# A change to a kernel

A Trainium2 kernel in raw Bass. Each change is traced through the code before it is run; then its result is given, and at the end why.

## The inputs

From the reference program:

~~~python
D_MODEL = 1024
BATCH = 1
SEQ = 2048
DEPTH = 1
DEC_BATCH = 8
DEC_SEQ = 4
PAST_LEN = 4096
PAGE_SIZE = 128
HEAD_DIM = 64
A_HEADS = 4
A_KV_HEADS = 2
A_WINDOW = 128
B_HEADS = 6
B_PATTERNS = ((128, 1), (512, 4), (2048, 16))
B_WINDOW_MAX = 2048
C_HEADS = 6
DECAY_LORA = 64
AAA_LORA = 64
GATE_LORA = 128
D_FF = 4 * D_MODEL
Q_BLOCK = 128
RMS_EPS = 1e-5
GN_EPS = 64e-5
A_Q = A_HEADS * HEAD_DIM
A_KV = A_KV_HEADS * HEAD_DIM
B_W = B_HEADS * HEAD_DIM
C_W = C_HEADS * HEAD_DIM
C_PROJ = 3 * C_W + DECAY_LORA + AAA_LORA + GATE_LORA
IN_COLS = A_Q + 2 * A_KV + 3 * B_W + C_PROJ
MIX_W = A_Q + B_W + C_W
IN_SPLITS = (A_Q, A_Q + A_KV, A_Q + 2 * A_KV, A_Q + 2 * A_KV + B_W,
             A_Q + 2 * A_KV + 2 * B_W, A_Q + 2 * A_KV + 3 * B_W)
C_SPLITS = (C_W, 2 * C_W, 3 * C_W, 3 * C_W + DECAY_LORA, 3 * C_W + DECAY_LORA + AAA_LORA)
kernel_name = 'hybrid_swa_sink_dilated_rwkv7_step'
~~~

The reference program's inputs, by name, type and shape:

~~~text
x_prompt: float32 [1, 2048, 1024]
x_sample: float32 [8, 4, 1024]
cache_a_k: float32 [1, 8, 128, 2, 64]
cache_a_v: float32 [1, 8, 128, 2, 64]
cache_b_k: float32 [1, 8, 2048, 6, 64]
cache_b_v: float32 [1, 8, 2048, 6, 64]
state_c_wkv: float32 [1, 8, 6, 64, 64]
state_c_shift: float32 [1, 8, 1408]
norm1_g: float32 [1, 1024]
norm2_g: float32 [1, 1024]
w_in: float32 [1, 1024, 3072]
w_out: float32 [1, 1024, 1024]
a_sink: float32 [1, 4]
c_mu: float32 [1, 1408]
c_w0: float32 [1, 384]
c_w2: float32 [1, 64, 384]
c_a0: float32 [1, 384]
c_a2: float32 [1, 64, 384]
c_g2: float32 [1, 128, 384]
c_k_k: float32 [1, 384]
c_k_a: float32 [1, 384]
c_r_k: float32 [1, 6, 64]
c_ln_w: float32 [1, 384]
c_ln_b: float32 [1, 384]
mlp_up: float32 [1, 1024, 4096]
mlp_down: float32 [1, 4096, 1024]
final_norm_g: float32 [1024]
~~~

## The kernel

This version passes the check below. Parts that the changes do not touch are left out, as marked.

~~~python
from collections import namedtuple
from contextlib import ExitStack
import numpy as np
import concourse.bass as bass
from concourse import mybir
F32 = mybir.dt.float32
F32R = mybir.dt.float32r
ACT = mybir.ActivationFunctionType
ALU = mybir.AluOpType
AX = mybir.AxisListType
P = 128
D = 1024
KC = D // P
SEQ, NB, NQ = 2048, 8, 4
# ... lines 15 to 47 left out
def keep_busy(pe, out, weights, moving, n):
    for _ in range(n):
        pe.matmul(out, weights, moving, start=True, stop=True)
# ... lines 51 to 54 left out
KH = KC // 2
# ... lines 56 to 67 left out
def project(nc, outer, xT, xtok, g1, ones, ident, w_fm, w_v, projT, vtok):
    with ExitStack() as ctx:
# ... lines 70 to 103 left out
        bank = [s.ps(n_(f"bank{i}"), [P, 512]) for i in range(8)]
# ... lines 105 to 147 left out
        both = lambda c: rows[:, 0:KC * 2 * CHUNKS[c][1]].rearrange("p (k t) -> p k t", k=KC)
        spare = lambda of, at, n, k: of[:, at:at + k * NC].rearrange("p (k t) -> p k t", k=k)[:, :, 0:n]
# ... lines 150 to 160 left out
        def split(ap, parts):
            at = [0]
            for part in parts:
                at.append(at[-1] + part.shape[1])
            return [ap[:, k0:k1, :] for k0, k1 in zip(at, at[1:])]
# ... lines 166 to 168 left out
        def _(sp):
# ... lines 170 to 185 left out
            def load_wa(q):
                if q == 2:
                    sp.wait_ge(v_done, NT)
                elif q >= 3:
# ... lines 190 to 243 left out
        def _(pe):
# ... lines 245 to 301 left out
            keep_busy(pe, bank[7][:, :], w_hi(NPQ - 1, 0)[:, 0, :], hh[:, 0:512], 15)
        @block.scalar
        def _(act):
# ... lines 305 to 334 left out
            def high_a(q):
# ... lines 336 to 338 left out
                elif q >= 2:
# ... lines 340 to 344 left out
            def high_h(c, i):
# ... lines 346 to 352 left out
                elif j >= T1:
# ... lines 354 to 371 left out
            for t in range(NT):
# ... lines 373 to 382 left out
                for i in {10: [0], 11: [1], 12: [2, 3], 13: [4], 14: [5], 15: [6]}.get(t, []):
# ... lines 384 to 403 left out
        def _(dve):
# ... lines 405 to 457 left out
            def sums(q, first=0, last=4):
                a21, a11, a12, a22 = (wslot(wa[q % 3][0], i) for i in range(4))
                s1, s2, s3, s4 = (wslot(ws[q % 2][0], i) for i in range(4))
                if first == 0:
# ... lines 462 to 464 left out
                    elif q >= 2:
# ... lines 466 to 515 left out
            for t in range(NT):
# ... lines 517 to 527 left out
                for k in {7: [0, 1, 2], 8: [3, 4, 5], 9: [6, 7]}.get(t, []):
                    norm(0, k)
                for i in {10: [0, 1], 11: [2, 3]}.get(t, []):
                    mix(0, i)
                for i in {11: [0], 12: [1], 13: [2, 3], 14: [4], 15: [5], 16: [6]}.get(t, []):
                    low_h(0, i)
            for q in range(NPQ):
# ... lines 535 to 542 left out
                elif q:
# ... lines 544 to 550 left out
                if c + 1 < len(CHUNKS):
                    for k in {2: [0, 1, 2], 3: [3, 4, 5], 4: [6, 7]}.get(i, []):
# ... lines 553 to 584 left out
def prompt_attention(nc, outer, projT, vtok, mask_w, mask_0, sinks, ident, mixT, shared):
# ... lines 586 to 603 left out
    with ExitStack() as ctx:
# ... lines 605 to 735 left out
        def _(pool):
# ... lines 737 to 749 left out
            def fill(n):
                pool.wait_ge(inverted, n + 1)
                if n >= DW:
                    pool.wait_ge(spread, (n - DW) // 2 + 1)
                pool.tensor_scalar(diag[:, n % DW, :], idt[:, :], rec[:, n % 8:n % 8 + 1], None,
                                   ALU.mult).then_inc(diagonal, 1)
# ... lines 756 to 758 left out
            for m in range(NM):
                u, t = tiles[m]
                for h in range(2):
                    fill(2 * m + h)
# ... lines 763 to 765 left out
        def _(pe):
            def score(m):
# ... lines 768 to 775 left out
                elif t == (NCL if u == 0 else 0):
# ... lines 777 to 799 left out
            def turn(m, i):
                u, t = tiles[m]
                at = turn_before[m] + i
# ... lines 803 to 805 left out
                if at >= 2:
                    if at % 2 == 0:
                        pe.wait_ge(v_copied, by_dve(at - 1))
                    else:
                        pe.wait_ge(s_copied, by_act(at - 1))
# ... lines 811 to 813 left out
                for h in heads:
                    for c in chunks:
                        n = 2 * m + h
                        tr = pe.transpose(tbank[at % 2][:, j, :], prob[n % PW][:, 1 + c * P:1 + (c + 1) * P], idt[:, :])
                        j += 1
                tr.then_inc(turned, 1)
            def copied(at):
                if at % 2 == 0:
                    pe.wait_ge(v_copied, by_dve(at + 1))
                else:
                    pe.wait_ge(s_copied, by_act(at + 1))
# ... lines 825 to 860 left out
            keep_busy(pe, tbank[0][:, 0, :], diag[:, 0, :], diag[:, 0, :], 12)
# ... lines 862 to 876 left out
            keep_busy(pe, tbank[0][:, 0, :], idt[:, :], idt[:, :], 12)
        def turn_copy(m, i, engine):
            u, t = tiles[m]
            at = turn_before[m] + i
# ... lines 881 to 883 left out
            engine.wait_ge(turned, at + 1)
            if kind == "near":
                if m >= NPN:
                    engine.wait_ge(near_used, m - NPN + 1)
                return (ptn[:, m % NPN, :, 0:nn, :],
                        tbank[at % 2][:, 0:2 * nn, :].rearrange("p (h j) q -> p h j q", h=2))
            if t % NCL == 0 and sup >= 2:
                wait_super(engine, sup - 2)
            if nh == 1:
                return (ptf[sup % 2][:, heads[0], 0:f, :, t % NCL, :],
                        tbank[at % 2][:, 0:f, :].rearrange("p j (g i) -> p j g i", g=NCL))
            if f == 1:
                return (ptf[sup % 2][:, :, 0, :, t % NCL, :],
                        tbank[at % 2][:, 0:2, :].rearrange("p h (g i) -> p h g i", g=NCL))
            return (ptf[sup % 2][:, :, 0:f, :, t % NCL, :],
                    tbank[at % 2][:, 0:2 * f, :].rearrange("p (h j) (g i) -> p h j g i", h=2, g=NCL))
        @block.scalar
        def _(act):
# ... lines 902 to 912 left out
            def copy_turn(m, i):
                at = turn_before[m] + i
                if at % 2 == 0:
# ... lines 916 to 935 left out
        def _(dve):
# ... lines 937 to 970 left out
            def copy_turn(m, i):
                at = turn_before[m] + i
                if at % 2:
# ... lines 974 to 1018 left out
    both = np.arange(2 * P)[None, :]
# ... lines 1020 to 1045 left out
class SampleAttention:
# ... lines 1047 to 1068 left out
        self.bank = s.ps("p3_bank", [P, 512])
# ... lines 1070 to 1131 left out
    def tensor(self, pe, slot):
        strip = lambda j: slice(STRIP * j, STRIP * (j + 1))
        def turn(chunks):
            for at, c0, w in chunks:
                tr = pe.transpose(self.bank[0:w, P * at:P * (at + 1)], self.row[:, c0:c0 + w], self.idt[:, :])
# ... lines 1137 to 1194 left out
    def scores_step(self, pe, n, job, i):
# ... lines 1196 to 1200 left out
        elif n:
# ... lines 1202 to 1338 left out
    mb = np.concatenate([offset_b(2048 + qn - sample_order()[None, :NKC])] + [own(g, offset_b(qn - qk)) for g in range(2)], 1)
    ma = np.concatenate([offset_a(A_WIN + qn - np.arange(A_WIN)[None, :])] + [own(g, offset_a(qn - qk)) for g in range(2)], 1)
    mb[head >= 6], ma[head >= 4] = 0.0, 0.0
    return mb.astype(np.float32), ma.astype(np.float32)
NP3 = 3
NZ = 11
GN_EPS = 64e-5
DECAY = float(np.exp(-0.5))
class Steps:
    def __init__(self, sem):
        self.sem, self.number, self.count, self.rehearse = sem, {}, 0, True
    def done(self, instruction, name, seg):
        self.count += 1
        if self.rehearse:
            self.number[name, seg] = self.count
        else:
            assert self.number[name, seg] == self.count, (name, seg)
            instruction.then_inc(self.sem, 1)
    def wait(self, eng, name, seg):
        if not isinstance(eng, Rehearsal) and (name, seg) in self.number:
            eng.wait_ge(self.sem, self.number[name, seg])
class Rehearsal:
    def __getattr__(self, name):
        return lambda *a, **k: self
def rwkv(nc, outer, tag, sample, src, shared, early, mixT, col0, state_out, side=None, ahead=None, stale=None):
    nb, nq = (NB, NQ) if sample else (1, 256)
    W = nb * nq
    C = NS if sample else 64
    nseg = 1 if sample else SEQ // W
    nch = W // C
    nc_ = 1 if sample else 2
    ngr = nch // nc_
    U = nc_ * NP3
    levels = [2] if sample else [2, 4, 8, 16, 32]
    parts = [slice(0, C), slice(HD, HD + C)] if sample else [slice(0, P)]
    half = lambda h: slice(HD * h, HD * h + HD)
    rows = lambda h: slice(HD * h, HD * h + C)
    with ExitStack() as ctx:
        s = Scope(nc, ctx, outer)
        n_ = lambda x: f"{tag}_{x}"
        z = s.sb(n_("z"), [P, NZ, nb, nq + 1]) if sample else shared.z
        th = s.sb(n_("th"), [P, W])
        sg = s.sb(n_("sg"), [P, W])
        big = lambda x: s.sb(n_(x), [P, NP3, W])
        several = lambda x, n: [big(f"{x}{i}") for i in range(n)]
        NPAR = 1 if sample else 2
        lw, av, kk, tA, tB, cs, Dp, Di, kp, yc = map(
            big, ("lw", "av", "kk", "tA", "tB", "cs", "Dp", "Di", "kp", "yc"))
        De_, be_, ka_, bv_, y_ = (several(x, NPAR) for x in ("De", "be", "ka", "bv", "y"))
        gg_ = several("gg", 1 if sample else 3)
        zs_ = [s.sb(n_(f"zs{i}"), [P, NZ, W]) for i in range(NPAR)]
        ar_ = [s.sb(n_(f"ar{i}"), [P, NP3, nch, 2, C]) for i in range(NPAR)]
        am = s.sb(n_("am"), [P, NP3, NB, C]) if sample else None
        vm = s.sb(n_("vm"), [P, NP3, NB, HD]) if sample else None
        um = s.sb(n_("um"), [P, NP3, NB, HD]) if sample else None
        par, omka, hka, hbias, w2, g2 = shared.par, shared.omka, shared.hka, shared.hbias, shared.w2, shared.g2
        hones, hmean, rko, id64, cc = shared.hones, shared.hmean, shared.rko, shared.id64, shared.cc
        hsum, hback = shared.hsum, shared.hback
        own_ = early if sample else shared
        mAB, mT1, mM1, idU, mL, scm = own_.mAB, own_.mT1, own_.mM1, own_.idU, own_.mL, own_.scm
        sh0, znew, rm = (early.sh0, early.znew, early.rm) if sample else (None, None, None)
        ksum = s.sb(n_("ksum"), [96, W])
        vsum = s.sb(n_("vsum"), [96, W])
        GA = s.sb(n_("GA"), [P, 2, nc_, NP3, 2, C])
        GB = s.sb(n_("GB"), [P, 2, nc_, NP3, 2, C])
        Tm = s.sb(n_("Tm"), [P, U, C])
        Tt = s.sb(n_("Tt"), [P, 2, U, C])
        Ys = s.sb(n_("Ys"), [P, U, C])
        ML = s.sb(n_("ML"), [P, len(levels), U, C])
        tok = s.sb(n_("tok"), [P, 2, 3, U, HD])
        rh = s.sb(n_("rh"), [P, NP3, HD])
        uu = s.sb(n_("uu"), [P, NP3, HD])
        NS0 = 1 if sample else 2
        S0 = early.S0 if sample else s.sb(n_("S0"), [P, NS0, NP3, nb, HD])
        S1 = s.sb(n_("S1"), [P, NP3, nb, HD])
        q = [s.ps(n_(f"q{i}"), [P, 512]) for i in range(6 if sample else 5)]
        pbanks = s.ps(n_("pb"), [P, 4, 256])
        pb = pbanks[:, 0:NP3, 0:W]
        c_in, z_in = own_.c_in, own_.z_in
        n_consts = own_.n_consts
        stored = s.sem(n_("stored"))
        V = Steps(s.sem(n_("vector_step")))
        S = Steps(s.sem(n_("scalar_step")))
        E = Steps(s.sem(n_("tensor_step")))
        G = Steps(s.sem(n_("pool_step")))
        zeroed = s.sem(n_("zeroed"))
        MU, W0, A0, KK, KA, LNW, LNB, RK = 0, 11, 14, 17, 20, 23, 26, 29
        pv = lambda base, p, sl=slice(0, P): par[sl, base + p:base + p + 1]
        bank = lambda i, n, w: q[i][:, 0:n * w].rearrange("p (u w) -> p u w", u=n)
        packed = lambda i, sl: q[i][sl, 0:U * C].rearrange("p (u w) -> p u w", u=U)
        many = lambda ap, n: ap.unsqueeze(1).broadcast_to([ap.shape[0], n, *ap.shape[1:]])
        y_bank = lambda sl, p, c0, n: q[5][sl, p * C + c0:p * C + c0 + n]
        hops = [] if sample else [(c, k) for c in range(nc_) for k in ("rhs", "u", "y")]
        LL = len(levels)
        PIECES = 10
        last_c = nc_ - 1
        def walk(levels_of, hop, prepare, finish, special, extra):
            for i in range(PIECES + 1):
                prepare(0, i)
            for G_ in range(nseg * ngr + 1):
                seg, g = divmod(G_, ngr)
                before_ = divmod(G_ - 1, ngr)
                left = [(*before_, c, k) for c, k in hops] if G_ else []
                def between(left=left):
                    if left:
                        hop(*left.pop(0))
                def after(l, seg=seg, g=g):
                    i = g * LL + l
                    if i == PIECES - 1 and seg + 1 < nseg:
                        prepare(seg + 1, i)
                    if seg:
                        finish(seg - 1, i)
                    if seg + 1 < nseg:
                        prepare(seg + 1, i if i < PIECES - 1 else PIECES)
                    extra(seg * PIECES + i)
                if seg < nseg:
                    levels_of(seg, g, between, after)
                while left:
                    hop(*left.pop(0))
            special()
            for i in range(PIECES):
# ... lines 1460 to 1465 stand in the diff
                for p, h in some:
# ... lines 1467 to 1472 stand in the diff
                    p, h = queries.pop(0)
# ... lines 1474 to 1479 stand in the diff
                    name, t_, p, h = updates.pop(0)
                    if (p, h) == (0, 0):
                        W_(V, name, 0)
                    rows_by = (vm if name == "vm" else um)[rows(h), p].rearrange("p b v -> p (b v)")
                    mm = e.matmul(q[p][half(h), 0:NB * HD], tok[rows(h), 0, t_, p, :], rows_by,
# ... lines 1485 to 1493 stand in the diff
                    W_(S, "tanh", seg); W_(V, "bv", seg - 1); W_(V, "yn", seg - 3)
                    for p in range(NP3):
                        mm = e.matmul(pb[:, p, :], w2[0:64, p * P:(p + 1) * P], th[0:64, :], start=True, stop=True)
                    E.done(mm, "w_pre", seg)
                if i == 2:
                    W_(S, "lw", seg)
                    for p in range(NP3):
                        mm = e.matmul(pb[:, p, :], w2[64:128, p * P:(p + 1) * P], zs[64:128, 9, :], start=True, stop=True)
                    E.done(mm, "a_pre", seg)
                if i == 3:
                    W_(S, "av", seg); W_(G, "sgate", seg)
                    for p in range(NP3):
                        mm = e.matmul(pb[:, p, :], g2[:, p * P:(p + 1) * P], sg[:, :], start=True, stop=True)
                    E.done(mm, "g_pre", seg)
                if i == 4:
                    W_(S, "gg", seg); W_(V, "kk2", seg)
                    for p in range(NP3):
                        mm = e.matmul(pb[32 * p:32 * p + 32, 0, :], hsum[:, :], tB[:, p, :], start=True, stop=True)
                    E.done(mm, "kksum", seg)
                if i == 5 and sample:
                    W_(V, "rho", seg)
                    state_queries(2)
                if i == 7:
                    W_(V, "sinv", seg); W_(S, "sd", seg - 2); W_(V, "yc", seg - 2)
                    for p in range(NP3):
                        mm = e.matmul(pb[:, p, :], hback[:, p, :], ksum[:, :],
                                      start=True, stop=True)
                    E.done(mm, "kback", seg)
                if i == 9:
                    W_(V, "kkn", seg); W_(V, "rkp", seg); W_(V, "yn", seg - 2)
                    for p in range(NP3):
                        mm = e.matmul(pb[:, p, :], rko[:, p, :], tA[:, p, :], start=True, stop=True)
                    E.done(mm, "bonus", seg)
# ... lines 1527 to 1536 stand in the diff
                    for p in range(NP3):
                        mm = e.matmul(pb[:, p, :], hmean[:, :], y_[seg % NPAR][:, p, :], start=True, stop=True)
                    E.done(mm, "mean", seg)
                    update(1)
                if i == 7:
                    W_(S, "ysq", seg); W_(V, "yc", seg)
                    for p in range(NP3):
                        mm = e.matmul(pb[32 * p:32 * p + 32, 0, :], hsum[:, :], tB[:, p, :], start=True, stop=True)
                    E.done(mm, "var", seg)
                    update(1)
                if i == 8:
                    W_(V, "rsd", seg); W_(V, "kkn", seg + 2)
                    for p in range(NP3):
                        mm = e.matmul(pb[:, p, :], hback[:, p, :], vsum[:, :],
                                      start=True, stop=True)
# ... lines 1552 to 1558 stand in the diff
                gc = g * nc_ + c
                pc, ps = previous(gc, seg)
                pg = (seg * ngr + g) % 2
                ar = ar_[seg % NPAR]
                if k == "rhs":
                    W_(V, ("state", pc), ps); W_(S, ("y", pc), ps)
                    if seg == 0 and gc == 0:
                        e.wait_ge(zeroed, 2)
                    for p, h in heads(NP3):
                        o = q[3][rows(h), p * HD:(p + 1) * HD]
                        e.matmul(o, ar[half(h), p, gc, 0, :], S0[half(h), gc % 2, p, 0, :], start=True, stop=False)
# ... lines 1570 to 1581 stand in the diff
                        o = q[4][half(h), p * HD:(p + 1) * HD]
                        e.matmul(o, tok[rows(h), pg, 0, c * NP3 + p, :], uu[rows(h), p, :], start=True, stop=False)
                        mm = e.matmul(o, tok[rows(h), pg, 1, c * NP3 + p, :], tok[rows(h), pg, 2, c * NP3 + p, :],
                                      start=False, stop=True)
                    E.done(mm, ("s", gc), seg)
                    for p, h in heads(NP3):
                        o = q[3][half(h), p * C:(p + 1) * C]
                        e.matmul(o, S0[half(h), gc % 2, p, 0, :], ar[half(h), p, gc, 1, :], start=True, stop=False)
                        e.matmul(o, uu[rows(h), p, :], GA[rows(h), pg, c, p, 1, :], start=False, stop=False)
                        mm = e.matmul(o, tok[rows(h), pg, 2, c * NP3 + p, :], GB[rows(h), pg, c, p, 1, :],
                                      start=False, stop=True)
                    E.done(mm, ("y", gc), seg)
            def levels_of(seg, g, between, after):
                pg = (seg * ngr + g) % 2
                pgr, pse = (g - 1, seg) if g else (ngr - 1, seg - 1)
                ar, be, ka, zs = (x[seg % NPAR] for x in (ar_, be_, ka_, zs_))
                for name in ("rho", "alpha", "beta", "kappa"):
                    W_(V, name, seg)
                for c in range(nc_):
                    gc = g * nc_ + c
                    if c:
                        W_(V, ("gab", gc - 1), seg)
                    else:
                        W_(V, ("tt", pgr, LL - 1), pse); W_(V, ("t", pgr, LL - 2), pse)
                        W_(S, ("ys", pgr, LL - 1), pse)
                    for b, x in ((0, be), (1, ka)):
                        for p, h in heads(NP3):
# ... lines 1609 to 1614 stand in the diff
                                u, gc1 = c1 * NP3 + p, g * nc_ + c1
                                mm = e.matmul(q[2][rows(h), u * C:(u + 1) * C], ar[half(h), p, gc1, 0, :],
                                              be[half(h), p, gc1 * C:(gc1 + 1) * C], start=True, stop=True)
                        E.done(mm, ("m", g), seg)
                if sample:
                    state_queries(1)
                for i, x in enumerate((be, ka, zs)):
                    if i == 0:
                        W_(V, ("T1", g), seg)
                    else:
                        W_(V, ("gab", g * nc_ + last_c), seg)
                    b = (2, 0, 1)[i]
                    for c1 in range(nc_):
                        for p, h in heads(NP3):
                            u = c1 * NP3 + p
# ... lines 1630 to 1635 stand in the diff
                units = [(c * NP3 + p, h) for c in range(nc_) for p, h in heads(NP3)]
                col = lambda u: slice(u * C, (u + 1) * C)
                for l in range(LL):
                    if l:
                        W_(V, ("t", g, l - 1), seg)
                    else:
                        W_(S, ("tok", g, 1), seg); W_(G, ("tt2", g), seg); W_(V, ("T2", g), seg)
                    W_(G, ("ml", g, l), seg)
# ... lines 1644 to 1649 stand in the diff
                        W_(V, ("tt", g, l - 1), seg)
                    if l == 0:
                        W_(S, ("tok", g, 2), seg); W_(S, ("tok", g, 0), seg)
                    if l < LL - 1:
                        for u, h in units:
                            mm = e.matmul(q[1][rows(h), col(u)], Tt[rows(h), pg, u, :], Ys[rows(h), u, :],
                                          start=True, stop=True)
                        E.done(mm, ("dt", g, l), seg)
                    for u, h in units:
# ... lines 1659 to 1664 stand in the diff
                    return
                W_(S, ("tok", 0, 2), 0); W_(V, ("gab", 0), 0)
                state_queries(2)
                state_rows(heads(NP3)[1:])
                for p, h in heads(NP3):
# ... lines 1670 to 1686 stand in the diff
            walk(levels_of, hop, prepare, finish, special, extra)
        def scalar_walk(e):
            W_ = lambda st, name, seg: st.wait(e, name, seg)
            cols_ = lambda ap, c: ap[:, c * NP3:(c + 1) * NP3]
            def prepare(seg, i):
                zs, De, gg = zs_[seg % NPAR], De_[seg % NPAR], gg_[seg % len(gg_)]
                if i == 0:
                    W_(V, "mixed_w", seg); W_(E, "g_pre", seg - 1)
                    S.done(e.activation(th[0:64, :], zs[0:64, 9, :], ACT.Tanh), "tanh", seg)
                    S.done(e.activation(sg[:, :], zs[:, 10, :], ACT.Tanh, scale=0.5), "sgate", seg)
                if i in (2, 3):
                    name, src_, dst, base = ((), (), ("lw", "w_pre", lw, 0), ("av", "a_pre", av, 3))[i]
                    W_(E, src_, seg)
                    if i == 2:
                        W_(V, "cprev", seg - 1)
                    else:
                        W_(V, "beta0", seg - 1)
                    for p in range(NP3):
                        a = e.activation(dst[:, p, :], pb[:, p, :], ACT.Tanh, scale=0.5,
                                         bias=hbias[:, base + p:base + p + 1])
                    S.done(a, name, seg)
                if i == 4:
                    W_(E, "g_pre", seg); W_(V, "out", seg - 3)
                    S.done(e.activation(gg[:, :, :], pb[:, :, :], ACT.Copy), "gg", seg)
                    W_(V, "cprev", seg); W_(V, ("state", nch - 1), seg - 2); W_(V, "kappa", seg - 1)
                    S.done(e.activation(De[:, :, :], cs[:, :, :], ACT.Exp, scale=-DECAY), "De", seg)
                    S.done(e.activation(Dp[:, :, :], lw[:, :, :], ACT.Exp, scale=-DECAY), "Dp", seg)
                    S.done(e.activation(Di[:, :, :], cs[:, :, :], ACT.Exp, scale=DECAY), "Di", seg)
                if i == 5:
                    W_(V, "ssmax", seg)
                    S.done(e.activation(ksum[:, :], ksum[:, :], ACT.Sqrt), "sroot", seg)
                if i in (6, 7, 8, 9) and ahead and not isinstance(e, Rehearsal):
                    for k in (2 * i - 12, 2 * i - 11):
                        ahead.high(e, k)
            def finish(seg, i):
                if i == 6:
                    W_(V, "yc", seg); W_(E, "kksum", seg + 2)
                    S.done(e.activation(tB[:, :, :], yc[:, :, :], ACT.Square), "ysq", seg)
                if i == 7:
                    W_(E, "var", seg); W_(E, "vback", seg - 1)
                    S.done(e.activation(vsum[:, :], pb[0:96, 0, :], ACT.Sqrt, bias=cc[0:96, 0:1], scale=1.0 / HD), "sd", seg)
            def hop(seg, g, c, k):
                gc = g * nc_ + c
                pc, ps = (gc - 1, seg) if gc else (nch - 1, seg - 1)
                W_(E, (k, gc), seg)
                if k == "rhs":
                    W_(E, ("u", pc), ps)
                    S.done(e.activation(rh[:, :, :], bank(3, NP3, HD), ACT.Copy), ("rhs", gc), seg)
                elif k == "u":
                    W_(E, ("y", pc), ps)
                    S.done(e.activation(uu[:, :, :], bank(4, NP3, HD), ACT.Copy), ("u", gc), seg)
                else:
                    W_(V, "yc", seg - 2)
                    S.done(e.activation(y_[seg % NPAR][:, :, gc * C:(gc + 1) * C], bank(3, NP3, C), ACT.Copy), ("y", gc), seg)
            def levels_of(seg, g, between, after):
                pg = (seg * ngr + g) % 2
                pgr, pse = (g - 1, seg) if g else (ngr - 1, seg - 1)
                for i, b in enumerate((2, 0, 1)):
                    W_(E, ("tok", g, i), seg)
                    for sl in parts:
                        a = e.activation(tok[sl, pg, i], q[b][sl, 0:U * HD].rearrange("p (u w) -> p u w", u=U), ACT.Copy)
                    S.done(a, ("tok", g, i), seg)
                for l in range(LL):
                    W_(E, ("yl", g, l), seg); W_(E, ("dtt", *((g, l - 1) if l else (pgr, LL - 1))), seg if l else pse)
                    for sl in parts:
                        a = e.activation(Ys[sl], packed(0, sl), ACT.Copy)
                    S.done(a, ("ys", g, l), seg)
                    between()
                    after(l)
            def special():
                if not sample:
                    return
                W_(E, ("rhs", 0), 0)
# ... lines 1760 to 1768 left out
            def extra(slot):
                if side and not isinstance(e, Rehearsal):
                    side.scalar(e, slot)
            walk(levels_of, hop, prepare, finish, special, extra)
        def vector_walk(e):
# ... lines 1774 to 1776 left out
            def low(k0, k1):
                if ahead and not isinstance(e, Rehearsal):
# ... lines 1779 to 1785 left out
            def prepare(seg, i):
# ... lines 1787 to 1795 left out
                for name, blocks in {0: (("mixed_w", range(9, NZ)),), 1: (("mixed", range(9)),)}.get(i, ()):
# ... lines 1797 to 1824 left out
                if i == 5:
                    W_(E, "kksum", seg); W_(E, "kback", seg - 1)
                    V.done(e.tensor_scalar(ksum[:, :], pb[0:96, 0, :], 1e-24, None, ALU.max), "ssmax", seg)
# ... lines 1828 to 1835 left out
                if i == 7:
                    W_(E, "kback", seg)
                    V.done(e.tensor_tensor(kk[:, :, :], kk[:, :, :], pb[:, :, :], ALU.mult), "kkn", seg)
# ... lines 1839 to 1858 left out
                if i == PIECES:
                    W_(E, "bonus", seg)
                    V.done(e.tensor_tensor(bv[:, :, :], zs[:, 6:9, :], pb[:, :, :], ALU.mult), "bv", seg)
            def finish(seg, i):
                own = lambda name: W_(V, name, seg)
                if i == 6:
# ... lines 1865 to 1867 left out
                    V.done(e.tensor_tensor(yc[:, :, :], y_[seg % NPAR][:, :, :], pb[:, :, :], ALU.subtract), "yc", seg)
# ... lines 1869 to 1871 left out
                if i == 8:
                    W_(E, "vback", seg)
                    V.done(e.tensor_tensor(yc[:, :, :], yc[:, :, :], pb[:, :, :], ALU.mult), "yn", seg)
# ... lines 1875 to 1897 left out
            def levels_of(seg, g, between, after):
                G_ = seg * ngr + g
                pg = G_ % 2
                pgr, pse = (g - 1, seg) if g else (ngr - 1, seg - 1)
                old = divmod(G_ - 2, ngr)
# ... lines 1903 to 1963 left out
            def extra(slot):
                if side and not isinstance(e, Rehearsal):
                    side.vector(e, slot)
            walk(levels_of, hop, prepare, finish, special, extra)
        def pool_walk(e):
            W_ = lambda st, name, seg: st.wait(e, name, seg)
            nothing = lambda *a: None
            def shift(seg):
                if seg < nseg:
# ... lines 1973 to 1977 left out
                    W_(E, "a_pre", seg - 2); W_(S, "sgate", seg - 2); W_(E, ("tok", ngr - 1, 2), seg - 2)
# ... lines 1979 to 1989 left out
                    W_(S, "sgate", seg)
                    G.done(e.tensor_scalar(sg[:, :], sg[:, :], 0.5, 0.5, ALU.mult, ALU.add), "sgate", seg)
                if i == 2:
                    W_(S, "lw", seg)
                    G.done(e.tensor_scalar(lw[:, :, :], lw[:, :, :], 0.5, 0.5, ALU.mult, ALU.add), "lw", seg)
            def levels_of(seg, g, between, after):
                G_ = seg * ngr + g
                pg = G_ % 2
                pgr, pse = (g - 1, seg) if g else (ngr - 1, seg - 1)
                old = divmod(G_ - 2, ngr)
                mt = lambda sl, c: GA[sl, pg, c, :, 0, :]
                part = lambda c: slice(c * NP3, (c + 1) * NP3)
                for c in range(nc_):
                    W_(V, ("gab", g * nc_ + c), seg)
                    if c == 0:
                        W_(E, ("u", old[1] * nc_ + last_c), old[0]); W_(E, ("yl", pgr, 0), pse)
                    for sl in parts:
                        i = e.tensor_tensor(Tt[sl, pg, part(c)], mt(sl, c), many(mM1[sl], NP3), ALU.mult)
                    G.done(i, ("tt1", g, c), seg)
                    for sl in parts:
                        i = e.tensor_tensor(ML[sl, 0, part(c)], mt(sl, c), many(mL[sl, 0], NP3), ALU.mult)
                    if c == last_c:
                        G.done(i, ("ml", g, 0), seg)
                    W_(G, ("tt1", g, c), seg)
                    for sl in parts:
                        i = e.tensor_tensor(Tt[sl, pg, part(c)], Tt[sl, pg, part(c)], many(idU[sl], NP3), ALU.add)
                G.done(i, ("tt2", g), seg)
                for l in range(1, LL):
                    W_(E, ("yl", pgr, l), pse)
                    for sl in parts:
                        for c in range(nc_):
                            i = e.tensor_tensor(ML[sl, l, part(c)], mt(sl, c), many(mL[sl, l], NP3), ALU.mult)
                    G.done(i, ("ml", g, l), seg)
                for l in range(LL):
                    after(l)
            walk(levels_of, nothing, prepare, nothing, nothing, nothing)
        walks = ((tensor_walk, E), (scalar_walk, S), (vector_walk, V), (pool_walk, G))
        for program, steps in walks:
            program(Rehearsal())
        for _, steps in walks:
            steps.rehearse, steps.count = False, 0
        block = ctx.enter_context(nc.Block())
        @block.sync
        def _(sp):
            def store(seg):
                V.wait(sp, "out", seg)
                sp.dma_start(mixT[:, :, col0 + W * seg:col0 + W * (seg + 1)].rearrange("k p t -> p k t"), yc[:, :, :]).then_inc(stored, 16)
            if ahead:
                ahead.load(sp)
            if side:
                side.load_consts(sp)
                side.load_until(sp, 0)
            for seg in range(nseg):
                if seg:
                    V.wait(sp, "carry", seg - 1)
                    sp.dma_start(z[:, :, 0, 1:nq + 1], src[:, :, W * seg:W * (seg + 1)].rearrange("z p t -> p z t")).then_inc(z_in, 16)
                if side and seg:
                    side.load_until(sp, PIECES * (seg - 1) - 1)
                if seg > 2:
                    store(seg - 3)
                if side and seg:
                    side.load_until(sp, PIECES * (seg - 1) + 1)
                if side and seg == nseg - 1:
                    side.load_early(sp)
                    stale.clear(sp)
            for seg in range(max(nseg - 3, 0), nseg):
                if side:
                    side.load_until(sp, PIECES * (seg + 2) - 1)
                store(seg)
            if side:
                side.store(sp)
            V.wait(sp, ("state", nch - 1), nseg - 1)
            sp.dma_start(state_out, S1[:, :, :, :] if sample else S0[:, nch % 2]).then_inc(stored, 16)
            sp.wait_ge(stored, 16 * (nseg + 1))
# ... lines 2064 to 2073 stand in the diff
        def _(act):
            act.wait_ge(c_in, 16 * n_consts)
            act.wait_ge(zeroed, 2 if sample else 1)
            scalar_walk(act)
        @block.vector
        def _(dve):
            dve.wait_ge(c_in, 16 * n_consts)
            if not sample:
                dve.memset(z[:, :, 0, 0:1], 0.0)
                dve.memset(cc[:, 0:1], GN_EPS)
                dve.tensor_scalar(hbias[:, :], par[:, W0:W0 + 6], 0.5, None, ALU.mult)
                dve.tensor_scalar(hka[:, :], par[:, KA:KA + 3], 0.5, None, ALU.mult)
                dve.tensor_scalar(omka[:, :], par[:, KA:KA + 3], -0.5, 1.0, ALU.mult, ALU.add)
                for p in range(NP3):
                    i = dve.tensor_scalar(rko[:, p, :], hones[:, :], pv(RK, p), None, ALU.mult)
                i.then_inc(zeroed, 1)
            if sample:
                dve.memset(tok[:, 0, 2].rearrange("p u w -> p (u w)"), 0.0)
                dve.memset(uu[:, :, :].rearrange("p u w -> p (u w)"), 0.0)
                dve.memset(am[:, :, :, :].rearrange("p a b c -> p (a b c)"), 0.0).then_inc(zeroed, 2)
            else:
                dve.memset(S0[:, 0].rearrange("p a b v -> p (a b v)"), 0.0).then_inc(zeroed, 1)
            vector_walk(dve)
        @block.gpsimd
        def _(pool):
            pool.wait_ge(c_in, 16 * n_consts)
            if not sample:
                pool.wait_ge(zeroed, 1)
            pool_walk(pool)
class RwkvShared:
    def __init__(self, nc, ctx, outer, cst, wts, zc):
        s = Scope(nc, ctx, outer)
        C, W, LL = 64, 256, 5
        self.zc = zc
        self.z = s.sb("cp_z", [P, NZ, 1, W + 1])
        self.par = s.sb("rw_par", [P, 32])
        self.omka = s.sb("rw_omka", [P, NP3])
        self.hka = s.sb("rw_hka", [P, NP3])
        self.hbias = s.sb("rw_hbias", [P, 6])
        self.w2 = s.sb("rw_w2", [P, 384])
        self.g2 = s.sb("rw_g2", [P, 384])
        self.hones = s.sb("rw_hones", [P, P])
        self.hmean = s.sb("rw_hmean", [P, P])
        self.rko = s.sb("rw_rko", [P, NP3, P])
        self.id64 = s.sb("rw_id64", [P, HD])
        self.cc = s.sb("rw_cc", [P, 1])
        self.hsum = s.sb("rw_hsum", [P, 32])
        self.hback = s.sb("rw_hback", [96, NP3, P])
        self.mAB = s.sb("cp_mAB", [P, 2, C])
        self.mT1 = s.sb("cp_mT1", [P, C])
        self.mM1 = s.sb("cp_mM1", [P, C])
        self.idU = s.sb("cp_idU", [P, C])
        self.mL = s.sb("cp_mL", [P, LL, C])
        self.scm = s.sb("cp_scm", [P, W])
        self.c_in = s.sem("rw_consts_in")
        self.z_in = s.sem("cp_z_in")
        self.consts = [(self.par[:, :], cst["par"]), (self.hones[:, :], cst["hones"]), (self.w2[:, :], wts["w2"]),
                       (self.g2[:, :], wts["g2"]), (self.hsum[:, :], cst["hsum"]), (self.hback[:, :, :], cst["hback"]),
                       (self.hmean[:, :], cst["hmean"]), (self.id64[:, :], cst["id64"]), (self.mAB[:, :, :], cst["cpAB"]),
                       (self.mT1[:, :], cst["cpT1"]), (self.mM1[:, :], cst["cpM1"]), (self.idU[:, :], cst["cpI"]),
                       (self.mL[:, :, :], cst["cpL"]), (self.scm[:, :], cst["cpscan"])]
        self.n_consts = len(self.consts)
    def load(self, sp):
        sp.dma_start(self.z[:, :, 0, 1:], self.zc[:, :, 0:256].rearrange("z p t -> p z t")).then_inc(self.z_in, 16)
        for dst, src in self.consts:
            sp.dma_start(dst, src).then_inc(self.c_in, 16)
class SampleEarly:
    def __init__(self, nc, ctx, outer, cst, zc, shift0, state0):
        s = Scope(nc, ctx, outer)
        self.ring = [s.sb(f"p3_ring{i}", [P, UNIT]) for i in range(3)]
        self.c_in = s.sem("cs_c_in")
        self.z_in = s.sem("cs_z_in")
        self.S0 = self.ring[0][:, :].rearrange("p (o a b v) -> p o a b v", o=1, a=NP3, b=NB)
        self.state0, self.zc, self.shift0, self.at = state0, zc, shift0, 0
        def take(*shape):
            n = int(np.prod(shape))
            names = " ".join("abcd"[:len(shape)])
            ap = self.ring[1][:, self.at:self.at + n]
            self.at += n
# ... lines 2153 to 2170 left out
def rwkv_constants():
    out = {}
    for tag, C, group, U, levels, W in (("cp", 64, 64, 6, [2, 4, 8, 16, 32], 256), ("cs", NS, NQ, 3, [2], NS)):
# ... lines 2174 to 2183 left out
        out[tag + "scan"] = f32(np.arange(W)[None] % group != 0 + 0 * np.arange(P)[:, None])
    same = (np.arange(P)[:, None] // HD == np.arange(P)[None, :] // HD).astype(np.float32)
    out["hones"], out["hmean"] = same, same / HD
# ... lines 2187 to 2254 left out
        self.bank = [s.ps(f"m_bank{i}", [P, 512]) for i in range(8)]
# ... lines 2256 to 2458 left out
def mlp(nc, outer, hand, x2, w_up, w_dn, fg, sel, uT, y_out):
# ... lines 2460 to 2462 left out
    with ExitStack() as ctx:
# ... lines 2464 to 2472 left out
        pair = lambda of, at=0: of[:, at:at + UN].rearrange("p (f t) -> p f t", f=2)
# ... lines 2474 to 2539 left out
        spare = lambda of, at, n, k: of[:, at:at + k * NC].rearrange("p (k t) -> p k t", k=k)[:, :, 0:n]
        def split(ap, parts):
            at = [0]
            for part in parts:
                at.append(at[-1] + part.shape[1])
            return [ap[:, k0:k1, :] for k0, k1 in zip(at, at[1:])]
# ... lines 2546 to 2723 left out
        def _(act):
# ... lines 2725 to 2753 left out
            def high_wd(j):
# ... lines 2755 to 2757 left out
                elif j == 1:
                    act.wait_ge(p_done, NPR * NUP)
                act.activation(wdh[j % 2], wdr[j % 2], ACT.Copy).then_inc(wd_high, 1)
            def high_ut(e):
# ... lines 2762 to 2764 left out
                elif e:
# ... lines 2766 to 2812 left out
        def _(dve):
# ... lines 2814 to 2834 left out
            def mix(c, i):
                f = fresh(c)
                at = 4 * (KH + c - 1)
                if i == 0:
                    dve.wait_ge(h_in, 32 * c)
                else:
                    dve.wait_ge(hand.mixed, at + i)
# ... lines 2842 to 2934 left out
            for q in range(NUP):
# ... lines 2936 to 2942 left out
                elif q:
# ... lines 2944 to 3037 left out
    I = {k: np.asarray(v) for k, v in inputs.items()}
# ... lines 3039 to 3108 left out
~~~

## The check

Each version is built for the chip and then run in the instruction-level simulator with its race detector on. The run must end, and the outputs must be finite and agree with the reference within bounds. A version can fail by a data race, a semaphore race, a deadlock, NaN or inf, wrong values, a read of memory that it has not written, or a refusal by the build. The simulator fills memory that was never written with NaN and refuses most reads of bytes that still belong to an earlier tile. The race detector takes semaphore waits and drains, with what follows from them, as order. Queue order serves between TensorE's matmuls and transposes, except in the row-tile case below; on another engine it does not order a compute instruction's write after an earlier compute instruction's read, whatever the distance. It also counts as data races, when nothing orders them, two engines on one PSUM bank and 32-partition quadrant, reads included; two matmuls from different row tiles of one tiling mode into one bank and quadrant; and two Pool instructions in which different Q7 cores both read or both write the same 16 partitions, the cores being counted from each operand's start partition. A wait on an engine's compute instruction covers its earlier compute instructions. Most reads of SBUF or PSUM bytes last written under another tensor's name are refused, padding included.

## Change 1, to the kernel above

~~~diff
--- before.py
+++ after.py
@@ -1460,6 +1460,9 @@
                 finish(nseg - 1, i)
         def tensor_walk(e):
             W_ = lambda st, name, seg: st.wait(e, name, seg)
+            def fill(n):
+                if not isinstance(e, Rehearsal):
+                    keep_busy(e, pbanks[:, 3, 0:P], hones[:, :], hones[:, :], n)
             def heads(n):
                 return [(p, h) for p in range(n) for h in range(2)]
             def state_rows(some):
@@ -1467,6 +1470,7 @@
                     for b in range(NB):
                         e.matmul(q[3][rows(h), p * HD:(p + 1) * HD], am[half(h), p, b, :], S0[half(h), 0, p, b, :],
                                  start=(p == 0 and b == 0), stop=False)
+                    fill(1)
             queries = heads(NP3)
             def state_queries(n):
                 for _ in range(n):
@@ -1474,6 +1478,7 @@
                     for b in range(NB):
                         e.matmul(y_bank(half(h), p, NQ * b, NQ), S0[half(h), 0, p, b, :],
                                  ar_[0][half(h), p, 0, 1, NQ * b:NQ * (b + 1)], start=(p == 0 and b == 0), stop=False)
+                    fill(1)
             updates = [(name, t_, p, h) for t_, name in ((1, "vm"), (0, "um")) for p, h in heads(NP3)] if sample else []
             def update(n):
                 for _ in range(min(n, len(updates))):
@@ -1485,9 +1490,8 @@
                                   start=(name == "vm"), stop=(name == "um"))
                     if not updates:
                         E.done(mm, ("s", 0), 0)
-            def fill(n):
-                if not isinstance(e, Rehearsal):
-                    keep_busy(e, q[4][:, 0:P], hones[:, :], hones[:, :], n)
+                    elif len(updates) % 2 == 0:
+                        fill(1)
             def prepare(seg, i):
                 zs = zs_[seg % NPAR]
                 if i == 1:
@@ -1527,10 +1531,7 @@
                     if sample:
                         state_queries(1)
                 if seg == 0:
-                    fill(({1: 3, 2: 3, 3: 2} if sample else {1: 6, 2: 6, 3: 5, 4: 16, 7: 3, 9: 7}).get(i, 0))
-            def last_fill(n):
-                if not isinstance(e, Rehearsal):
-                    keep_busy(e, q[4 if sample else 3][:, 0:P], hones[:, :], hones[:, :], n)
+                    fill(({1: 3, 2: 3, 3: 2, 4: 2, 7: 1} if sample else {1: 6, 2: 6, 3: 5, 4: 16, 7: 3, 9: 7}).get(i, 0))
             def finish(seg, i):
                 if i == 5:
                     W_(S, ("y", nch - 1), seg); W_(V, "bv", seg); W_(V, "yn", seg - 1); W_(V, "ssmax", seg + 2)
@@ -1552,7 +1553,7 @@
                     E.done(mm, "vback", seg)
                     update(len(updates))
                 if seg == nseg - 1:
-                    last_fill(({8: 24} if sample else {5: 6, 7: 8, 8: 34}).get(i, 0))
+                    fill(({8: 24} if sample else {5: 6, 7: 8, 8: 34}).get(i, 0))
             def previous(gc, seg):
                 return (gc - 1, seg) if gc else (nch - 1, seg - 1)
             def hop(seg, g, c, k):
@@ -1570,12 +1571,16 @@
                         mm = e.matmul(o, GB[rows(h), pg, c, p, 0, :], tok[rows(h), pg, 2, c * NP3 + p, :],
                                       start=False, stop=True)
                     E.done(mm, ("rhs", gc), seg)
+                    if seg == nseg - 1 and g == ngr - 1:
+                        fill(2)
                 elif k == "u":
                     W_(S, ("rhs", gc), seg); W_(V, ("tt", g, LL - 1), seg); W_(V, ("state", pc), ps)
                     for p, h in heads(NP3):
                         mm = e.matmul(q[4][rows(h), p * HD:(p + 1) * HD], Tt[rows(h), pg, c * NP3 + p, :],
                                       rh[rows(h), p, :], start=True, stop=True)
                     E.done(mm, ("u", gc), seg)
+                    if seg == nseg - 1 and g == ngr - 1:
+                        fill(2)
                 else:
                     W_(S, ("u", gc), seg)
                     for p, h in heads(NP3):
@@ -1609,6 +1614,8 @@
                             mm = e.matmul(q[b][rows(h), p * 2 * C:(p + 1) * 2 * C], x[half(h), p, gc * C:(gc + 1) * C],
                                           ar[half(h), p, gc].rearrange("p a c -> p (a c)"), start=True, stop=True)
                     E.done(mm, ("gab", gc), seg)
+                    if sample:
+                        fill(2)
                     if c == 0:
                         for c1 in range(nc_):
                             for p, h in heads(NP3):
@@ -1630,6 +1637,8 @@
                             f = x[half(h), p + (6 if i == 2 else 0), (g * nc_ + c1) * C:(g * nc_ + c1 + 1) * C]
                             mm = e.matmul(q[b][rows(h), u * HD:(u + 1) * HD], f, id64[half(h), :], start=True, stop=True)
                     E.done(mm, ("tok", g, i), seg)
+                    if sample:
+                        fill(1)
                 if sample:
                     W_(V, "am", 0)
                     state_rows(heads(NP3)[0:1])
@@ -1644,6 +1653,8 @@
                     for u, h in units:
                         mm = e.matmul(q[0][rows(h), col(u)], ML[rows(h), l, u, :], Tm[rows(h), u, :], start=True, stop=True)
                     E.done(mm, ("yl", g, l), seg)
+                    if sample:
+                        fill(3)
                     between()
                     W_(S, ("ys", g, l), seg)
                     if l:
@@ -1659,6 +1670,8 @@
                         mm = e.matmul(q[2][rows(h), col(u)], Ys[rows(h), u, :], Tt[rows(h), pg, u, :],
                                       start=True, stop=True)
                     E.done(mm, ("dtt", g, l), seg)
+                    if sample:
+                        fill(1)
                     after(l)
             def special():
                 if not sample:
@@ -1670,17 +1683,20 @@
                     mm = e.matmul(q[3][rows(h), p * HD:(p + 1) * HD], GB[rows(h), 0, 0, p, 0, :], tok[rows(h), 0, 2, p, :],
                                   start=False, stop=(p == NP3 - 1))
                 E.done(mm, ("rhs", 0), 0)
+                fill(3)
                 W_(S, ("rhs", 0), 0); W_(V, ("tt", 0, LL - 1), 0)
                 for p, h in heads(NP3):
                     mm = e.matmul(q[4][rows(h), p * HD:(p + 1) * HD], Tt[rows(h), 0, p, :], rh[rows(h), p, :],
                                   start=True, stop=True)
                 E.done(mm, ("u", 0), 0)
+                fill(3)
                 W_(S, ("u", 0), 0)
                 for p, h in heads(NP3):
                     o = y_bank(half(h), p, 0, C)
                     e.matmul(o, uu[rows(h), p, :], GA[rows(h), 0, 0, p, 1, :], start=False, stop=False)
                     mm = e.matmul(o, tok[rows(h), 0, 2, p, :], GB[rows(h), 0, 0, p, 1, :], start=False, stop=(p == NP3 - 1))
                 E.done(mm, ("y", 0), 0)
+                fill(2)
             def extra(slot):
                 if side and not isinstance(e, Rehearsal):
                     side.tensor(e, slot)
@@ -2064,10 +2080,10 @@
         @block.tensor
         def _(pe):
             if sample:
-                keep_busy(pe, q[4][:, 0:P], hones[:, :], hones[:, :], 16)
+                keep_busy(pe, pbanks[:, 3, 0:P], hones[:, :], hones[:, :], 16)
             pe.wait_ge(c_in, 16 * n_consts)
             if not sample:
-                keep_busy(pe, q[4][:, 0:P], hones[:, :], hones[:, :], 22)
+                keep_busy(pe, pbanks[:, 3, 0:P], hones[:, :], hones[:, :], 22)
                 pe.wait_ge(zeroed, 1)
             tensor_walk(pe)
         @block.scalar
~~~

### Trace

**Step 1, the hunks in order.**
- H1: `fill(n)` moves to the top of `tensor_walk`. Its output changes from `q[4][:, 0:P]` to `pbanks[:, 3, 0:P]`.
- H2, H3: `state_rows` and `state_queries` end each (p, h) turn with `fill(1)`.
- H4: the old `fill` is removed. `update` gets `elif len(updates) % 2 == 0: fill(1)`.
- H5: the sample fill table gains `4: 2, 7: 1`. `last_fill`, which wrote `q[4]` for the sample and `q[3]` for the prompt, is removed.
- H6: `finish` in the last segment calls `fill` instead of `last_fill`.
- - H7: `hop` gains `fill(2)` after `rhs` and after `u`, in the last group of the last segment.
- - H8, H9: in the sample, `levels_of` gains `fill(2)` after `gab` and `fill(1)` after each `tok`.
- - H10, H11: in the sample, `fill(3)` after `yl` and `fill(1)` after `dtt`.
- - H12: `special` gains fills after `rhs`, `u` and `y`.
- - H13: the `keep_busy` calls before and after the `c_in` wait write `pbanks[:, 3, 0:P]`.
No semaphore is added, and no wait or increment is removed.

**Step 2, where the new target lies.** `pbanks = s.ps(n_("pb"), [P, 4, 256])` holds 4 × 256 fp32 = 4096 bytes per partition, which is two banks of 2048 bytes. Planes 0 and 1 (bytes 0 to 2047) fill the first bank. Planes 2 and 3 (bytes 2048 to 4095) fill the second. The fill writes bytes 3072 to 3583 on all 128 partitions, so it touches all four quadrants of the second bank. `pb = pbanks[:, 0:NP3, 0:W]` with NP3 = 3 uses planes 0 to 2, so `pb[:, 2, :]` lies in the bank that the fill writes. The bytes are disjoint, but the bank is shared. The Trainium skill's PSUM page says that two engines on one bank and quadrant collide even at different columns, and that reads count. Question: can ScalarE or VectorE be reading `pb[:, 2, :]` while a fill runs?

**Step 3, legality and names.** `keep_busy` issues `pe.matmul(out, weights, moving, start=True, stop=True)`. The weights are `hones` [128, 128], the moving operand is `hones` [128, 128], and the output is [128, 128] within one bank, so the shapes are legal. `fill` is now defined before `state_rows`, `state_queries` and `update`, and in rehearsal it does nothing, so the `Steps` counts stay as they were. `hones` was already the operand before the change. No new bytes are read by these instructions.

**Step 4, accumulation bits.** `start=True` clears the written-bits of the whole second bank of `pbanks`. The printed writers of `pb` (`w_pre`, `a_pre`, `g_pre`, `kback`, `bonus`, `mean`, `vback`, and `kksum` and `var` in plane 0) all carry `start=True, stop=True`, so no open group in that bank loses a partial sum. The open groups of the sample are in `q[3]`, `q[5]` and `q[p]` (p = 0 to 2), which are other tensors. Values are not hurt by the cleared bits. The suspicion of lost accumulation ends here.

**Step 5, first trip: prompt, seg 0, i = 1.** The TensorE stream writes `pb[:, p, :]` for p = 0, 1, 2, then `E.done(mm, "w_pre", seg)` puts the increment on the p = 2 matmul. Next in the stream is `fill(... {1: 6, ...})`, six matmuls into plane 3. No wait stands between that increment and these six fills in the printed lines: the branches `i == 2` to `i == 9` are skipped, and `if seg == 0:` leads directly to the fill.
On ScalarE, `prepare(0, 2)` does `W_(E, "w_pre", 0)` and then three activations reading `pb[:, p, :]`, the last with p = 2. Its other wait is `("cprev", -1)`, which is not in `number`, so it emits nothing. ScalarE's only relation to TensorE is the `w_pre` count. That increment comes from an instruction ahead of the fills, so it covers only what precedes it. The fills run after it, and ScalarE is free from the same moment.
The reverse order does not exist either: TensorE's first wait on that read is `W_(S, "lw", seg)` at i = 2, after the six fills. So the read of `pb[:, 2, :]` by ScalarE and the writes to plane 3 by TensorE are unordered, in one bank and in all quadrants. This is a data race by the check's rule.

**Step 6, other trips of the same kind.** At i = 3, five fills follow `g_pre`, while ScalarE's `gg` copy reads `pb[:, :, :]` after waiting on `g_pre` only. At i = 2, six fills follow `a_pre`, while ScalarE's `av` read waits on `a_pre`. At i = 7, three fills follow `kback`, while VectorE's `kkn` multiplies by `pb[:, :, :]`. At i = 9, seven fills follow `bonus`, while VectorE's `bv` reads `pb`. At i = 4 the reader of `kksum` takes `pb[0:96, 0, :]`, which is plane 0 in the first bank, and `gg` is awaited beforehand, so that place is clean.

**Step 7, the sample and the tail.** In the sample, W = 8 × 4 = 32, but the plane stride is still 256, so plane 2 shares the bank there too. Its i = 1, 2, 3 fills (3, 3, 2) repeat the pattern of step 5, and the new entry 7: 1 follows `kback`. In `finish`, `fill` at i = 8 issues 24 or 34 matmuls after `vback`, while VectorE's `yn` reads `pb[:, :, :]` after waiting on `vback` alone. At i = 5 the prompt's six follow `mean`, and `yc` reads `pb`. The fills in `levels_of` may add further overlaps with `pb` readers, because `after` interleaves `prepare` there.

**Step 8, did the old target have this?** Before, the six fills at i = 1 wrote `q[4]`, a different tensor and bank from `pb`, so the read of `pb[:, 2, :]` met no fill in its bank. The change creates the meeting rather than inheriting it.

**Step 9, start-up fills.** The 16 or 22 `keep_busy` matmuls precede the `w_pre` matmuls in TensorE order, so the `w_pre` increment covers them before any `pb` reader. That access closes.

**Step 10, forecast.** The build should accept the kernel, and the values should agree. The first fault is the bank conflict between TensorE's plane-3 fills and ScalarE's read of `pb[:, 2, :]` after `w_pre`. It is unordered on every schedule and repeats at several later steps. The race detector is expected to report a data race.

Verdict before the run: it fails with a data race (chance of passing: 3 in 100).

### Result

The version failed with a data race.

~~~text
PsumBankConflict: PSUM bank conflict (core 0): Activation READ(cp_pb) and the earlier PE WRITE(cp_pb) both use PSUM bank 7, partitions 0-31, and nothing orders them: the earlier instruction is PE instruction #5299 and engine Activation is only synchronized with PE instructions through #5293.
Prior Instruction I-11839 :  PE Matmult out=[dt.float32@cp_pb_set+768:[[1024, 128], [1, 128]]] in=[dt.float32@rw_hones_set:[[128, 128], [1, 128]], dt.float32@rw_hones_set:[[128, 128], [1, 128]]] start_tensor_calc=True stop_tensor_calc=True tile_size=(128, 128) tile_position=(0, 0) 
Current Instruction I-18795 : ACT Activation out=[dt.float32@cp_lw_set+512:[[768, 128], [1, 256]]] in=[dt.float32@cp_pb_set+512:[[1024, 128], [1, 256]], dt.float32@rw_hbias_set+2:[[6, 128], [1, 1]], 0.5, 0] func=ActivationFunctionType.Tanh  update:S[cp_scalar_step]++1
~~~

## Trying a fix

Step 5 found this fault. Activation's `lw` read of `cp_pb` at offset 512 (plane 2) meets PE Matmult I-11839 at offset 768 (plane 3), both in bank 7. Activation is ordered only through PE #5293; the six fills follow, the last being #5299. Fills need banks without concurrent readers: the sample's `pb` fits in one; the prompt needs `q[4]` early, `q[1]` late.

~~~diff
--- before.py
+++ after.py
@@ -1414,5 +1414,12 @@
         q = [s.ps(n_(f"q{i}"), [P, 512]) for i in range(6 if sample else 5)]
         pbanks = s.ps(n_("pb"), [P, 4, 256])
-        pb = pbanks[:, 0:NP3, 0:W]
+        if sample:
+            pb = pbanks[:, 0, 0:NP3 * W].rearrange("p (a w) -> p a w", a=NP3)
+            idle = pbanks[:, 3, 0:P]
+            tail = idle
+        else:
+            pb = pbanks[:, 0:NP3, 0:W]
+            idle = q[4][:, 0:P]
+            tail = q[1][:, 0:P]
         c_in, z_in = own_.c_in, own_.z_in
         n_consts = own_.n_consts
@@ -1461,7 +1468,7 @@
         def tensor_walk(e):
             W_ = lambda st, name, seg: st.wait(e, name, seg)
-            def fill(n):
+            def fill(n, out=idle):
                 if not isinstance(e, Rehearsal):
-                    keep_busy(e, pbanks[:, 3, 0:P], hones[:, :], hones[:, :], n)
+                    keep_busy(e, out, hones[:, :], hones[:, :], n)
             def heads(n):
                 return [(p, h) for p in range(n) for h in range(2)]
@@ -1554,5 +1561,5 @@
                     update(len(updates))
                 if seg == nseg - 1:
-                    fill(({8: 24} if sample else {5: 6, 7: 8, 8: 34}).get(i, 0))
+                    fill(({8: 24} if sample else {5: 6, 7: 8, 8: 34}).get(i, 0), tail)
             def previous(gc, seg):
                 return (gc - 1, seg) if gc else (nch - 1, seg - 1)
@@ -1573,5 +1580,5 @@
                     E.done(mm, ("rhs", gc), seg)
                     if seg == nseg - 1 and g == ngr - 1:
-                        fill(2)
+                        fill(2, tail)
                 elif k == "u":
                     W_(S, ("rhs", gc), seg); W_(V, ("tt", g, LL - 1), seg); W_(V, ("state", pc), ps)
@@ -1581,5 +1588,5 @@
                     E.done(mm, ("u", gc), seg)
                     if seg == nseg - 1 and g == ngr - 1:
-                        fill(2)
+                        fill(2, tail)
                 else:
                     W_(S, ("u", gc), seg)
@@ -2081,8 +2088,8 @@
         def _(pe):
             if sample:
-                keep_busy(pe, pbanks[:, 3, 0:P], hones[:, :], hones[:, :], 16)
+                keep_busy(pe, idle, hones[:, :], hones[:, :], 16)
             pe.wait_ge(c_in, 16 * n_consts)
             if not sample:
-                keep_busy(pe, pbanks[:, 3, 0:P], hones[:, :], hones[:, :], 22)
+                keep_busy(pe, idle, hones[:, :], hones[:, :], 22)
                 pe.wait_ge(zeroed, 1)
             tensor_walk(pe)
~~~

In the sample, three planes of 32 columns take 384 bytes of the first bank, so the second serves only fills. The prompt's early fills return to `q[4]`. Its late fills use `q[1]`, which has no later writer and whose last reader is likely `("t", g, LL - 2)`, awaited before the last level. No PSUM or semaphore count is added. The remaining risks are left-out readers of `q[1]` or of `pb`, and a row-tile rule; they look small. Chance of passing: 88 in 100.

The patched version passed the check.

The run confirms that the sample's compact `pb`, `q[4]` and `q[1]` give the fills banks free of unordered readers; the patched version was not run on a chip. It cures the fault, adds no wait and keeps every fill, giving up only `pbanks` as the prompt's target. The last reader of `q[1]` was a guess at left-out lines. "the prompt needs `q[4]` early, `q[1]` late" is too strong for the fills in `finish`: `last_fill` used `q[3]` there before. No hunk was tested alone.

## Why change 1 failed

The deciding rule stands in the check and in the Trainium skill's PSUM page: guard by bank and quadrant, since disjoint columns still collide, reads included. Before the change, the fills wrote `q[4]`, or `q[3]` in the prompt's tail, so no fill entered a bank of `pb`.

On a chip nothing keeps the accesses apart. The same page gives `PSUM_COLLISION` and wrong data when they overlap. Whether this particular pair overlaps in time is not run.

The trace in hindsight. Steps 2 and 5 decided the case, and both hold: the first placed planes 2 and 3 in one bank, and the second showed that the `w_pre` increment precedes the six fills.

The further places in steps 6 and 7 (`gg`, `av`, `kkn`, `bv`, and the tail after `vback`) follow from the printed lines, but the run of change 1 stopped at the first fault, so it reported none of them. In the patched version none of them keeps a fill in a bank of `pb`: the sample fills plane 3, whose bank `pb` has left, and the prompt fills `q[4]` in `prepare` and `q[1]` in the tail. Step 7 left overlaps from the fills in `levels_of` as a possibility; those fills run in the sample alone and also go to the bank that `pb` has left. The reason that step 7 gave is false there: the sample has one segment, so its `after` calls neither `prepare` nor `finish`. What could still meet them is an access begun earlier, such as the `bv` read, and whether a wait covers that one rests on left-out lines.

To carry over. When dummy matmuls are moved to unused columns of a PSUM tensor, compute which 2 KiB bank those columns share. Then check that every other engine's access to that bank, in the quadrants that the dummies write, is ordered with the dummies, which an increment placed before them does not do.
